# A change to a kernel

A Trainium2 kernel in raw Bass. Each change is traced through the code before it is run; then its result is given, and at the end why.

## The inputs

From the reference program:

~~~python
D_MODEL = 1024
BATCH = 1
SEQ = 512
DEPTH = 2
DEC_BATCH = 1
DEC_SEQ = 512
PAST_LEN = 128
GRID_W = 64
EPS = 1e-6
MLA_HEADS = 8
QK_NOPE = 64
QK_ROPE = 32
V_DIM = 64
Q_LORA = 256
KV_LORA = 256
ROPE_THETA = 10000.0
ATTN_BLOCK = 128
MLA_WIDTH = MLA_HEADS * V_DIM
NA_HEADS = 8
NA_DIM = 64
NA_WIN_H = 8
NA_WIN_W = 16
NA_WIDTH = NA_HEADS * NA_DIM
MIX0_WIDTH = MLA_WIDTH + NA_WIDTH
IN0_SIZES = (Q_LORA, KV_LORA, QK_ROPE, NA_WIDTH, NA_WIDTH, NA_WIDTH, MIX0_WIDTH)
IN0_WIDTH = sum(IN0_SIZES)
ML_HEADS = 4
ML_INNER = 2 * D_MODEL
ML_DIM = ML_INNER // ML_HEADS
ML_CONV = 5
QKV_BLOCK = 4
QKV_NB = ML_INNER // QKV_BLOCK
ML_CHUNK = 128
N_EVEN = (DEPTH + 1) // 2
N_ODD = DEPTH // 2
kernel_name = 'hybrid_mla_natten_mlstm_encoder'
~~~

The reference program's inputs, by name, type and shape:

~~~text
x_prompt: float32 [1, 512, 1024]
x_sample: float32 [1, 512, 1024]
c_prompt: float32 [1, 1024]
c_sample: float32 [1, 1024]
g_norm: float32 [2, 1024]
w_ada: float32 [2, 1024, 3072]
b_ada: float32 [2, 3072]
g_final: float32 [1024]
w_in0: float32 [1, 1024, 3104]
g_qlat: float32 [1, 256]
g_kvlat: float32 [1, 256]
w_uq: float32 [1, 256, 768]
w_ukv: float32 [1, 256, 1024]
na_rpb: float32 [1, 8, 15, 31]
w_out0: float32 [1, 1024, 1024]
w_in1: float32 [1, 1024, 4096]
conv_w: float32 [1, 5, 2048]
conv_b: float32 [1, 2048]
w_q: float32 [1, 512, 4, 4]
w_k: float32 [1, 512, 4, 4]
w_v: float32 [1, 512, 4, 4]
w_gate: float32 [1, 6144, 16]
b_gate: float32 [1, 16]
g_mh: float32 [1, 2048]
skip: float32 [1, 2048]
w_out1: float32 [1, 2048, 1024]
~~~

## The kernel

This version passes the check below. Parts that the changes do not touch are left out, as marked.

~~~python
from collections import namedtuple
import concourse.bass as bass
from concourse import mybir
F32 = mybir.dt.float32
F32R = mybir.dt.float32r
ALU = mybir.AluOpType
ACT = mybir.ActivationFunctionType
AX = mybir.AxisListType
P = 128
D = 1024
T = 512
G = 2
DC = D // P
TM = T // P
EPS = 1e-6
LAT = 256
HEADS = 8
NOPE, ROPE, VD = 64, 32, 64
QK = NOPE + ROPE
NA_D = 64
GRID_W = 64
# ... lines 22 to 32 left out
BLK_W = GRID_W // TM
VA = dict(c=(0, 16), gn=(16, 32), bada=(32, 80), gfin=(80, 88), gq=(88, 90), gkv=(90, 92), convb=(92, 108))
VB = dict(convw=(0, 80), gmh=(80, 96), skip=(96, 112))
# ... lines 36 to 42 stand in the diff
CONST_EARLY = CONST["perm"][0]
FOLD_QKV, FOLD_GATE, FOLD_BIF, FOLD_W = 0, 3 * 64, 3 * 64 + 3 * 16 * 16, 3 * 64 + 3 * 16 * 16 + 2
B_LAT, B_NAQK, B_NAV, B_KR = 0, 4, 12, 16
B_GATE, B_OUT0 = 17, 25
N_ZEARLY = 3
B_ZEARLY, B_XM, B_Z, B_OUT1 = 33, 33 + N_ZEARLY, 49, 65
B_END = 81
# ... lines 50 to 56 stand in the diff
    g_s=16, g_skx=16, g_t=16, g_tr=16, g_u=16, g_v=16, g_vf=16, g_vh=16, g_xh=16, g_xs=16, h_hi=16, h_lo=16, h_scaled=16,
    kr_done=1, lat_add=2, lat_ln=2, lat_ms=2, lat_ready=4, lat_rstd=2, lat_sq=4, ln_done=1, ms_full=2, naqk_hi=8, naqk_lo=8, nav_full=4, nav_out=4,
    nx_add=8, nx_ln=1, nx_ms=1, nx_sq=8, rstd_done=2, sg_done=8, sg_in0=64, sg_in1=64, sg_out0=64, sg_out1=64, shl=0,
# ... lines 60 to 64 left out
def out1_block(b):
    quad, n = divmod(b - B_OUT1, 8)
    return 4 * quad + n % 4, n // 4
def trunk(nc, xs, rows_in, fold_in, w_ada, blocks_in, up_q, up_kv, rpb_pad, const_in, out):
# ... lines 69 to 74 left out
    def sem(name):
        if name not in sems:
            sems[name] = nc.alloc_semaphore(name)
        return sems[name]
# ... lines 79 to 81 left out
    def take(n, at=None):
        lo = free[0] if at is None else at
        if at is None:
            free[0] += (n + 7) // 8 * 8
        assert lo + n <= 53200, (lo, n)
        return nc.alloc_sbuf_tensor_at(f"at_{lo}_{n}", [P, n], F32, offset=arena_at + 4 * lo)[:, :]
    def chunks(ap, w):
        return ap.rearrange("p (c w) -> p c w", w=w)
    def take_r(name, n, at=None):
        lo = free[0] if at is None else at
        if at is None:
            free[0] += n
        assert lo + n <= 53200, (name, lo, n)
        return nc.alloc_sbuf_tensor_at(name, [P, n], F32R, offset=arena_at + 4 * lo)[:, :]
    const = take(CONST_W)
    def cst(name, rows=P):
        a, b = CONST[name]
        return const[0:rows, a:b]
# ... lines 100 to 110 left out
    xT_lo = free[0]
    xT = chunks(take(DC * T), T)
# ... lines 113 to 137 left out
    N0 = W0 + 12 * T
    Q0 = N0 + 24 * T
    K0, V0 = Q0 + 8 * T, Q0 + 16 * T
# ... lines 141 to 143 left out
    kr = take(T)
# ... lines 145 to 148 left out
    assert free[0] <= N0
    uq_r = (chunks(take_r("uq_hi", 2 * 768, at=xT_lo), 768), chunks(take_r("uq_lo", 2 * 768, at=at_uq), 768))
    ukv_r = (chunks(take_r("ukv_hi", 2 * 1024, at=xT_lo + 2 * 768), 1024), chunks(take_r("ukv_lo", 2 * 1024, at=at_ukv), 1024))
    lat_r = (chunks(take_r("lat_hi", 4 * T, at=V0 + 4 * T), T), chunks(take_r("lat_lo", 4 * T, at=at_lat), T))
    up_pieces = [(w[:, k], w_r[0][:, k], w_r[1][:, k]) for w, w_r in ((uq, uq_r), (ukv, ukv_r)) for k in range(2)]
# ... lines 154 to 160 stand in the diff
    sq = chunks(take(2 * T, at=W0 + 4 * T), T)
    naq = pair("naq", N0, N0 + 4 * T, n=4)
    nak = pair("nak", N0 + 8 * T, N0 + 12 * T, n=4)
    def by_token(at):
        return take(4 * T, at=at).rearrange("p (m h d) -> p m h d", m=TM, h=HEADS)
    nav = by_token(N0 + 20 * T)
# ... lines 167 to 174 stand in the diff
    navT = chunks(take(2 * T, at=htmp_lo), T)
    lsq = chunks(take(4 * T, at=N0 + 20 * T), T)
    ada_q = [take(2 * T, at=V0 + n * T) for n in (2, 9)]
    ada_rows = take(T, at=acc_lo)
    nsq = chunks(take(2 * T, at=N0 + 22 * T), T)
    nacc = take(T, at=V0)
    x_next = chunks(take(DC * T, at=V0 + T), T)
    y_rstd = take(T, at=V0)
    lnl = chunks(take(2 * T, at=V0 + 4 * T), T)
    lrs = chunks(take(2 * T, at=V0 + 6 * T), T)
# ... lines 185 to 222 left out
    def ps(n):
        return PS[n // 2][:, n % 2 * T:n % 2 * T + T]
# ... lines 225 to 264 left out
    def ada_add(dve, p):
        dve.wait_ge(sem("ada_T"), p + 1)
        lo = VA["bada"][0] + 2 * DC * p
# ... lines 268 to 270 left out
        dve.tensor_tensor(o, src, bias, ALU.add).then_inc(sem("mod_set"), 1)
# ... lines 272 to 282 left out
    def p_sync(sp):
# ... lines 284 to 286 left out
        for k in range(DC):
            if k == 1:
                sp.dma_start(xT, xs[0]).then_inc(sem("xT_in"), 16)
# ... lines 290 to 337 left out
    def p_scalar(act):
# ... lines 339 to 341 left out
        act.wait_ge(sem("xT_in"), 16)
# ... lines 343 to 347 left out
        for c in range(DC):
            groups[0].act_h(act, 0, 0, h_A, which=(c,))
            if 2 <= c < 2 + IC - F_LATE:
# ... lines 351 to 353 left out
                act.activation(Gt[:, n], b[:, 0:P], ACT.Copy).then_inc(sem("p_kept"), 1)
                act.activation(BDv[:, n], b[:, P:2 * P], ACT.Copy).then_inc(sem("p_kept"), 1)
# ... lines 356 to 416 left out
    def group(g):
        def at(name, n):
            return PER_GROUP[name] * g + n
# ... lines 420 to 427 left out
                act.wait_ge(sem("blk_done"), n - PAIRS + 1)
# ... lines 429 to 481 left out
        def act_h(act, n, l, h, which=range(DC)):
# ... lines 483 to 495 left out
                    last.then_inc(sem("blk_done"), 1)
# ... lines 497 to 501 left out
            last.then_inc(sem("blk_done"), 1)
# ... lines 503 to 508 left out
            last.then_inc(sem("blk_done"), 1)
# ... lines 510 to 573 left out
                        sp.wait_ge(sem("blk_done"), B_END * g + 1)
# ... lines 575 to 591 left out
        def a_gpsimd(pool):
            def latent_squares():
                for n in range(2):
                    pool.wait_ge(sem("lat_sq"), at("lat_sq", 2 * (n + 1)))
                    pool.tensor_tensor(lsq[:, 2 * n], lsq[:, 2 * n], lsq[:, 2 * n + 1], ALU.add).then_inc(sem("lat_add"), 1)
# ... lines 597 to 601 left out
            band = cst("band").rearrange("p (b c) -> p b c", b=2).unsqueeze(2).to_broadcast(parts)
            edge = cst("edge").unsqueeze(2).unsqueeze(3).to_broadcast(parts)
# ... lines 604 to 616 left out
        def a_tensor(pe):
            def token_major(c):
                if c == 0:
                    pe.wait_ge(sem("rstd_done"), at("rstd_done", 1))
                pe.wait_ge(sem("a_dve" if c % 2 else "a_act"), at("a_dve" if c % 2 else "a_act", 2 + c // 2 + 1))
# ... lines 622 to 627 left out
            def bank_free(b):
                if b < B_NAQK:
                    pe.wait_ge(sem("a_dve" if b % 2 else "a_act"), at("a_dve" if b % 2 else "a_act", b // 2 + 1))
                elif b < B_NAV:
                    pe.wait_ge(sem("naqk_lo"), at("naqk_lo", b - B_NAQK + 1))
                elif b < B_KR:
                    pe.wait_ge(sem("a_dve" if b % 2 else "a_act"), at("a_dve" if b % 2 else "a_act", 2 + (b - B_NAV) // 2 + 1))
# ... lines 635 to 638 left out
            for b in range(B_OUT0):
                if b == B_NAQK + 5:
                    for n in range(2):
# ... lines 642 to 644 left out
                        pe.matmul(ps(5 + n), cst("ones"), lsq[:, 2 * n], start=True, stop=True).then_inc(sem("lat_ms"), 1)
# ... lines 646 to 674 left out
        def a_vector(dve):
            for b in range(B_OUT0):
                if b < B_NAQK and b % 2:
                    dve.wait_ge(sem("blk_done"), at("blk_done", b + 1))
                    dve.tensor_copy(lat[:, b], ps(b % 4)).then_inc(sem("a_dve"), 1)
# ... lines 680 to 686 left out
                if B_NAV <= b < B_KR and b % 2:
                    dve.wait_ge(sem("blk_done"), at("blk_done", b + 1))
                    dve.tensor_copy(by_block(navT[:, (b - B_NAV) % 2]), in_blocks(ps(b % 4))).then_inc(sem("a_dve"), 1)
# ... lines 690 to 718 left out
        def a_scalar(act):
            def nav_evict(c):
                act.wait_ge(sem("nav_full"), at("nav_full", c + 1))
                act.activation(nav[:, :, 2 * c:2 * c + 2], ps(7 if c % 2 else 4).rearrange("p (m h d) -> p m h d", m=TM, h=2),
                               ACT.Copy).then_inc(sem("nav_out"), 1)
            for b in range(B_OUT0):
                if b == 3 and g:
                    groups[g - 1].fin_rstd(act, FIN_BANK)
                if b == B_NAQK + 2:
                    for c in range(4):
                        act.wait_ge(sem("a_dve" if c % 2 else "a_act"), at("a_dve" if c % 2 else "a_act", c // 2 + 1))
                        act.activation(lsq[:, c], lat[:, c], ACT.Square).then_inc(sem("lat_sq"), 1)
                if b == B_NAV:
# ... lines 732 to 736 left out
                    for n in range(2):
                        act.wait_ge(sem("lat_ln"), at("lat_ln", n + 1))
                        act.activation(lrs[:, n], lnl[:, n], ACT.Exp, scale=-0.5).then_inc(sem("lat_rstd"), 1)
                if b < B_NAQK and b % 2 == 0:
                    act.wait_ge(sem("blk_done"), at("blk_done", b + 1))
                    act.activation(lat[:, b], ps(b % 4), ACT.Copy).then_inc(sem("a_act"), 1)
                if B_NAQK <= b < B_NAV:
                    n = b - B_NAQK
                    act.wait_ge(sem("blk_done"), at("blk_done", b + 1))
# ... lines 746 to 749 left out
                    else:
                        act.activation(nak[0][:, n - 4], ps(b % 4), ACT.Copy).then_inc(sem("naqk_hi"), 1)
                if B_NAV <= b < B_KR and b % 2 == 0:
                    act.wait_ge(sem("blk_done"), at("blk_done", b + 1))
                    act.activation(by_block(navT[:, (b - B_NAV) % 2]), in_blocks(ps(b % 4)), ACT.Copy).then_inc(sem("a_act"), 1)
                if b == B_KR:
                    act.wait_ge(sem("blk_done"), at("blk_done", b + 1))
                    act.activation(kr[0:2 * ROPE], ps(b % 4)[0:2 * ROPE], ACT.Copy).then_inc(sem("kr_done"), 1)
                if b >= B_GATE:
                    c = b - B_GATE
                    act.wait_ge(sem("blk_done"), at("blk_done", b + 1))
# ... lines 761 to 768 left out
                if B_GATE <= b < B_GATE + 4:
# ... lines 770 to 773 left out
                        else:
                            act.wait_ge(sem("h_scaled"), DC)
                        act.wait_ge(sem("lat_ready"), at("lat_ready", 4))
# ... lines 777 to 841 stand in the diff
                pe.wait_ge(sem("const_in"), 16)
            for n in range(J_END):
                o = b_bank(n)
                if g == 0 and n == TURN_BANK[2] - 4:
# ... lines 846 to 864 stand in the diff
                                     k == 0, k == 1)
                last.then_inc(sem("b_full"), 1)
        HALVES = 2 * HEADS + HEADS
# ... lines 868 to 875 stand in the diff
        GATED_PV = (4, 8, 12, 16, 18, 20, 22, 24)
        def s_bank(j):
            return 2 * (j % 2)
        V_BANK = (6, 7, 5, 6)
        def c_sync(sp):
            def bias(h):
                if h >= 3:
                    sp.wait_ge(sem("c_max"), at("c_max", MLA_END + h - 2))
                sp.dma_start(T2[:, h % 3], t2_masked[h]).then_inc(sem(f"t2_in{h % 3}"), 16)
            def gate(c):
# ... lines 886 to 903 stand in the diff
            gate(7)
        def c_tensor(pe):
# ... lines 906 to 938 stand in the diff
                n = (u - HEADS) // 2
                if j == MLA_END:
                    pe.wait_ge(sem("c_exp"), at("c_exp", j))
                else:
                    pe.wait_ge(sem("c_max"), at("c_max", j))
                for m in range(TM):
                    for s, (a, b) in enumerate(((0, 0), (0, 1), (1, 0))):
                        for e in range(2):
                            r = 64 * e
                            o = ps(s_bank(j + e) + m // 2)[:, 2 * P * (m % 2):2 * P * (m % 2 + 1)]
                            last = pe.matmul(o.rearrange("p (b r c) -> p b r c", b=2, c=BLK_W), naq[a][r:r + 64, n, m * P:(m + 1) * P],
                                             key_cols(nak[b][r:r + 64, n], m), start=(s == 0), stop=(s == 2))
                            if m == TM - 1 and s == 2:
                                last.then_inc(sem("c_s"), 1)
            NEAR = ((3, 0), (0, 0)), ((1, 1), (2, 0)), ((0, 1), (1, 0)), ((2, 1), (3, 1))
            def turn(j):
# ... lines 955 to 961 stand in the diff
                    for s in (2 * q, 2 * q + 1):
                        for e in range(2):
                            col = 2 * P * (s % 2) + P * e
                            m, k = (e, s) if j < MLA_END else (NEAR[s][e][0] // 2, 2 * (NEAR[s][e][0] % 2) + NEAR[s][e][1])
                            last = pe.transpose(ps(4 + q)[:, col:col + P], Pt[:, j % 4, m, k * P:(k + 1) * P], ident)
                    last.then_inc(sem("c_t"), 1)
            def values_of_two(j):
                u, half = attention_pair(j)
                n = u // 2
                if j == 1:
                    pe.wait_ge(sem("b_v"), at("b_v", TM))
                if half == 0 and n >= 2:
                    pe.wait_ge(sem("d_tmp"), at("d_tmp", n - 1))
                pe.wait_ge(sem("c_pa"), at("c_pa", j + 1))
                if u >= HEADS:
                    near_values(j, n)
                    return
                for s in range(TM):
# ... lines 980 to 987 stand in the diff
            def near_values(j, n):
                for s, v in enumerate((0, 2, 1, 3)):
                    if s == 2:
                        pe.wait_ge(sem("c_pd"), at("c_pd", j + 1))
                    for e in range(2):
                        o = ps(6 + n % 2)[64 * e:64 * e + 64]
                        w = nav[:, v, (2 * n + e) % HEADS]
                        if v % 3:
                            parts = [(by_col(o)[:, :, BLK_W * v - HALF_W:BLK_W * v + 3 * HALF_W].rearrange("p r (i c) -> p i r c", c=BLK_W), 0, 2)]
# ... lines 997 to 1035 left out
        def c_vector(dve):
            def lo_o(c):
                dve.wait_ge(sem("d_hi"), at("d_hi", c + 1))
                dve.tensor_tensor(o_D[1][:, c], otmp[c % 2], o_D[0][:, c].bitcast(F32), ALU.subtract).then_inc(sem("d_o"), 1)
            def gate(c):
# ... lines 1041 to 1044 left out
                dve.tensor_tensor(otmp[c % 2], ps(6 + c % 2), sg0[:, c % 2], ALU.mult).then_inc(sem("d_tmp"), 1)
            for i in range(HALVES + 7):
# ... lines 1047 to 1050 left out
                if i < HALVES:
                    u, half = attention_pair(i)
                    dve.wait_ge(sem("c_s"), at("c_s", i + 1))
# ... lines 1054 to 1056 left out
                    else:
# ... lines 1058 to 1060 left out
                        for m in range(TM):
                            lo, wrap = 2 * P * (m % 2), 2 * P * (m // (TM - 1))
# ... lines 1063 to 1071 left out
                if i in GATED and i > MLA_END:
                    gate(GATED.index(i))
                if LT <= i < HALVES + LT:
# ... lines 1075 to 1077 left out
                        dve.wait_ge(sem("c_pv"), at("c_pv", j - 3))
                    dve.tensor_copy(PT[j % 4][:, T:2 * T], ps(5)).then_inc(sem("c_pd"), 1)
        def c_scalar(act):
# ... lines 1081 to 1088 stand in the diff
                    act.wait_ge(sem("d_tmp"), at("d_tmp", c + 1))
                    act.activation(o_D[0][:, c], otmp[c % 2], ACT.Copy).then_inc(sem("d_hi"), 1)
                if 1 <= i < TM:
                    latent_evict(i)
                if LT <= i < HALVES + LT:
# ... lines 1094 to 1097 left out
                    act.activation(PT[j % 4][:, 0:T], ps(4), ACT.Copy).then_inc(sem("c_pa"), 1)
                if i < HALVES:
                    u = attention_pair(i)[0]
                    act.wait_ge(sem("c_max"), at("c_max", i + 1))
                    if i == 3:
                        act.wait_ge(sem("b_vf"), at("b_vf", TM))
                    if i >= 4:
                        act.wait_ge(sem("c_t"), at("c_t", 2 * (i - 3)))
                    for m, n in enumerate(range(stats(i).start, stats(i).stop)):
                        if u < HEADS:
                            last = act.activation(Pt[:, i % 4, m], ps(s_bank(i) + m), ACT.Exp, bias=nmx[:, n:n + 1],
                                                  accum_out=rsum[:, n:n + 1])
                        else:
                            near = Pt[:, i % 4, m // 2, 2 * P * (m % 2):2 * P * (m % 2 + 1)]
# ... lines 1112 to 1125 stand in the diff
                    p = chunks(Pt[:, j % 4].rearrange("p u t -> p (u t)"), w)[:, m]
                    last = pool.tensor_scalar(p, p, rinv[:, n:n + 1], 1.0, ALU.mult, ALU.mult)
                last.then_inc(sem("c_nrm"), 1)
        MS_BANK, BIAS_BANK, Z_BANK = 7, 2, (0, 1, 3)
        def out0(pe, j, k):
# ... lines 1131 to 1141 left out
            if k == DC - 1:
                last.then_inc(sem("blk_done"), 1)
        def d_tensor(pe):
            for c in range(N_ZEARLY):
# ... lines 1146 to 1161 left out
                last.then_inc(sem("blk_done"), 1)
        def d_vector(dve):
            if g == 0:
                dve.wait_ge(sem("shl"), at("shl", 1))
                dve.tensor_tensor(shl[:, :, G:2 * G], mod[:, 1, 0:DC, :], shl[:, :, 0:G].bitcast(F32), ALU.subtract).then_inc(sem("shl"), 1)
# ... lines 1167 to 1173 stand in the diff
                    dve_split(dve, B_OUT0 + j + PAIRS)
                dve.wait_ge(sem("y_hi"), at("y_hi", j + 1))
                dve.scalar_tensor_tensor(y_E[1][:, j], xT[:, j], scl[:, 1, j, g:g + 1], y_E[0][:, j].bitcast(F32),
                                         ALU.mult, ALU.subtract).then_inc(sem("y_lo"), 1)
            dve_split(dve, B_OUT0 + DC - 1 + PAIRS)
        def d_scalar(act):
            for j in range(DC):
# ... lines 1181 to 1183 left out
                act.activation(y_E[0][:, j], xT[:, j], ACT.Copy, scale=scl[:, 1, j, g:g + 1]).then_inc(sem("y_hi"), 1)
                if j >= 2:
                    act.wait_ge(sem("sq_added"), at("sq_added", j - 1))
                act.activation(sq[:, j % 2], xT[:, j], ACT.Square).then_inc(sem("sq_done"), 1)
            act_split(act, B_OUT0 + DC - 1 + PAIRS)
        def d_sync(sp):
            stream_weights(sp, B_ZEARLY)
            sp.wait_ge(sem("x_upd"), at("x_upd", DC))
            sp.dma_start(x_kept, xT.rearrange("p c w -> p (c w)")).then_inc(sem("x_out"), 16)
# ... lines 1193 to 1205 left out
        def pe_first_two(pe):
            for e, part in ((0, range(6)), (1, range(4)), (0, (6, 7)), (1, range(4, DC))):
# ... lines 1208 to 1213 left out
                if k == DC - 1:
                    last.then_inc(sem("blk_done"), 1)
        def act_up(act):
            act.wait_ge(sem("ms_full"), at("ms_full", 1))
            act.activation(rstd, ps(MS_BANK), ACT.Ln, bias=cst("eps"), scale=1.0 / D).then_inc(sem("ln_done"), 1)
            act.wait_ge(sem("ln_done"), at("ln_done", 1))
            act.activation(rstd, rstd, ACT.Exp, scale=-0.5).then_inc(sem("rstd_done"), 1)
# ... lines 1221 to 1229 left out
            for c in range(IC):
                act.wait_ge(sem("blk_done"), at("blk_done", B_XM + c + 1))
                act.activation(xm[:, c], up_bank(c), ACT.Copy).then_inc(sem("e_xm"), 1)
# ... lines 1233 to 1244 left out
        def dve_up(dve):
# ... lines 1246 to 1248 left out
            if g == 0:
                dve.wait_ge(sem("blk_done"), at("blk_done", B_XM))
                parts = ps(BIAS_BANK)[:, 0:2 * N_ZEARLY * G].rearrange("p (e s r) -> p e r s", s=2, r=G)
                dve.tensor_reduce(zb.rearrange("p (e r) -> p e r", r=G), parts, AX.X, ALU.add).then_inc(sem("z_bias"), 1)
            def early_z(c):
                dve.wait_ge(sem("blk_done"), at("blk_done", B_ZEARLY + c + 1))
                if c >= 2:
                    dve.wait_ge(sem(f"z_out{c % 2}"), at(f"z_out{c % 2}", 16 * (c // 2)))
                dve.tensor_tensor(sz[:, c % 2], ps(Z_BANK[c]), rstd, ALU.mult).then_inc(sem("z_norm"), 1)
            for c in range(2):
                early_z(c)
            for c in range(IC):
# ... lines 1261 to 1267 left out
                dve.tensor_scalar(y, src, vb("convw", 2 * IC + c), None, ALU.mult).then_inc(sem("e_conv"), 1)
                for n, t in enumerate((0, 1, 3, 4)):
                    d = t - 2
                    lo, hi = max(0, -d), T - max(0, d)
                    dve.wait_ge(sem("e_conv"), at("e_conv", TAPS * c + n + 1))
                    dve.scalar_tensor_tensor(y[:, lo:hi], src[:, lo + d:hi + d], vb("convw", t * IC + c),
                                             y[:, lo:hi], ALU.mult, ALU.add).then_inc(sem("e_conv"), 1)
# ... lines 1275 to 1285 left out
        def pe_gate_sum(pe):
            pe.wait_ge(sem("f_sc"), at("f_sc", 1))
            pe.matmul(ps(GATE_BANK)[0:40], cst("sel"), gate_part, start=True, stop=True).then_inc(sem("f_pe"), 1)
# ... lines 1289 to 1292 left out
        def e_sync(sp):
# ... lines 1294 to 1338 left out
            if g + 1 < G:
                sp.dma_start(x_next, xs[g + 1]).then_inc(sem("xn_in"), 16)
            z_back(3, (0, 1))
            sp.dma_start(xT.rearrange("p c w -> p (c w)"), x_kept).then_inc(sem("x_back"), 16)
# ... lines 1343 to 1413 left out
        def e_tensor(pe):
# ... lines 1415 to 1496 left out
            def out1(b):
                j, half = out1_block(b)
# ... lines 1499 to 1508 left out
                last.then_inc(sem("blk_done"), 1)
# ... lines 1510 to 1548 left out
        def e_scalar(act):
# ... lines 1550 to 1561 left out
            def decay(h, i):
# ... lines 1563 to 1568 left out
                for d in range(2):
# ... lines 1570 to 1573 left out
                    lo, hi = (0, i * P) if d == 0 else ((i + 1) * P, T)
                    if hi > lo:
                        act.activation(sl[:, lo:hi], Abc[:, d, lo:hi], ACT.Exp, bias=a).then_inc(sem("g_D"), 1)
            def normalise(h, m):
                act.wait_ge(sem("g_rs"), at("g_rs", 4 * h + m + 1))
                act.activation(xm[:, h * HC + m], ps(4 + m), ACT.Identity, bias=hrs[:, 4 + m:5 + m],
                               scale=hrs[:, m:m + 1]).then_inc(sem("g_hn"), 1)
# ... lines 1581 to 1596 left out
                act.wait_ge(sem("blk_done"), at("blk_done", B_Z + c + 1))
# ... lines 1598 to 1645 left out
            for b in range(B_TAIL + 1, B_END):
# ... lines 1647 to 1662 left out
                j, half = out1_block(b)
# ... lines 1664 to 1670 left out
        def e_vector(dve):
# ... lines 1672 to 1704 left out
            def gate_columns():
                dve.wait_ge(sem("f_pe"), at("f_pe", 3))
                src = ps(GATE_BANK)[:, 0:64].rearrange("p (m k r) -> p m k r", m=4, k=2)
                dve.tensor_scalar(cols[:, :, 0], src[:, :, 0], -1.0, None, ALU.mult).then_inc(sem("f_colc"), 1)
# ... lines 1709 to 1719 left out
            def weights(h, i):
# ... lines 1721 to 1724 left out
                for d in range(2):
                    lo, hi = reach(d, i)
                    dve.scalar_tensor_tensor(sl[d][:, lo:hi], ps(i)[:, lo:hi], ML_D ** -0.5, sl[d][:, lo:hi],
                                             ALU.mult, ALU.mult, accum_out=den[:, i, d:d + 1]).then_inc(sem("g_P"), 1)
# ... lines 1729 to 1737 left out
                lo, hi = i * P, (i + 1) * P
# ... lines 1739 to 1742 left out
                dve.scalar_tensor_tensor(Pn[:, i, lo:hi], sl[1][:, lo:hi], r[:, 1:2], Pn[:, i, lo:hi],
                                         ALU.mult, ALU.add).then_inc(sem("g_Pn"), 1)
# ... lines 1745 to 1826 left out
            for b in range(B_TAIL + 2, B_END):
# ... lines 1828 to 1833 left out
                j, half = out1_block(b)
                if half:
                    dve.wait_ge(sem("blk_done"), at("blk_done", b + 1))
                    dve.scalar_tensor_tensor(xT[:, j], ps(j), mod[:, 1, 16 + j, g:g + 1], xT[:, j],
                                             ALU.mult, ALU.add).then_inc(sem("x_upd"), 1)
# ... lines 1839 to 1880 left out
def constants():
    import numpy as np
    c = np.zeros((P, CONST_W), np.float32)
    def put(name, v, rows=P):
        a, b = CONST[name]
        c[0:rows, a:b] = v
    put("ident", np.eye(P))
    perm = np.zeros((P, P))
    for b in range(0, P, 32):
        for m in range(16):
# ... lines 1891 to 1897 stand in the diff
    put("cos", np.tile(np.cos(ang).T, (8, 1)))
    put("sin", np.tile(np.sin(ang).T, (8, 1)))
    s, t = np.arange(P)[:, None], np.arange(P)[None, :]
    put("dmf", np.where(t < s, -NEG, 0.0))
    put("dmb", np.where(t > s, -NEG, 0.0))
    col, key = np.arange(P)[:, None] % BLK_W, np.arange(2 * BLK_W)[None, :]
    put("band", np.where((key >= col) & (key < col + WIN_W), 0.0, NEG))
    put("edge", np.where(col // HALF_W == np.arange(2)[None, :], 0.0, NEG))
    put("blk", (np.arange(P)[:, None] // 4 == np.arange(32)[None, :]).astype(np.float32))
# ... lines 1907 to 1911 left out
    sel = np.zeros((P, 40), np.float32)
# ... lines 1913 to 1919 left out
def vectors(a):
    import numpy as np
    rows = np.zeros((2 * P, P), np.float32)
    def put(at, v):
        v = v.reshape(-1, P)
        rows[at:at + len(v)] = v
# ... lines 1926 to 1932 left out
def blocks(w_in0, w_out0, w_in1, w_out1):
# ... lines 1934 to 1937 left out
    for b in range(B_END):
# ... lines 1939 to 1954 left out
        else:
            j, half = out1_block(b)
# ... lines 1957 to 1999 left out
~~~

## The check

Each version is built for the chip and then run in the instruction-level simulator with its race detector on. The run must end, and the outputs must be finite and agree with the reference within bounds. A version can fail by a data race, a semaphore race, a deadlock, NaN or inf, wrong values, a read of memory that it has not written, or a refusal by the build. The simulator fills memory that was never written with NaN and refuses most reads of bytes that still belong to an earlier tile.

## Change 1, to the kernel above

~~~diff
--- before.py
+++ after.py
@@ -36,7 +36,7 @@
 CONST = {}
 _at = 0
 for _n, _w in (("ident", P), ("blk", 32), ("ones", P), ("mf", 1), ("mb", 1), ("eps", 1), ("one", 1), ("mhalf", 1), ("pad", 3),
-               ("perm", P), ("cos", T), ("sin", T), ("dmf", P), ("dmb", P), ("band", 2 * BLK_W), ("edge", 2), ("sel", 40), ("krsum", 2 * ROPE)):
+               ("perm", P), ("cos", T), ("sin", T), ("dmf", P), ("dmb", P), ("band", 2 * BLK_W), ("edge", 2), ("sel", 40), ("krsum", 2 * P)):
     CONST[_n] = (_at, _at + _w)
     _at += _w
 CONST_W = _at
@@ -50,7 +50,7 @@
 SLOTS = 3
 PAIRS = 2
 PER_GROUP = dict(
-    a_act=4, a_dve=4, b_act=10, b_full=13, b_kn=4, b_kn_act=4, b_kpe=1, b_kpes=7, b_qr=4, b_qr_act=4, b_rs=1, b_kt=1, b_t0=2, b_t1=3, b_v=4, b_vf=4, blk_done=81,
+    a_act=4, a_dve=4, b_act=21, b_full=14, b_dve=22, b_pool=4, b_v=4, b_vf=4, blk_done=81,
     c_exp=24, c_max=24, c_nrm=24, c_pa=24, c_pd=24, c_pv=24, c_ri=24, c_s=24, c_t=48, d_hi=8, d_o=8, d_tmp=8, e_conv=80, e_xc=16,
     e_xm=16, f_colc=2, f_dve=10, f_pe=3, f_row=4, f_sc=4, fin_ms=1, fin_rs=1, fin_y=8, g_Am=8, g_D=56, g_P=32, g_Pn=16,
     g_ab=128, g_ar=16, g_dve=80, g_fac=32, g_hn=16, g_kf=16, g_kh=16, g_kk=16, g_mv=16, g_num=16, g_ph=16, g_pt=16, g_rs=16,
@@ -154,7 +154,8 @@
     up_pieces += [(lat[:, c], lat_r[0][:, c], lat_r[1][:, c]) for c in range(4)]
     Pt = take(8 * T, at=W0).rearrange("p (s u t) -> p s u t", s=4, t=T)
     T2 = chunks(take(3 * T, at=W0 + 8 * T), T)
-    PT = [take(2 * T, at=at) for at in (V0 + 4 * T, V0 + 6 * T, N0 + 16 * T, N0 + 18 * T)]
+    PT_two = [take(4 * T, at=at) for at in (V0 + 4 * T, N0 + 16 * T)]
+    PT = [PT_two[n // 2][:, 2 * T * (n % 2):2 * T * (n % 2 + 1)] for n in range(4)]
     sg_new = chunks(take(2 * T, at=V0), T)
     sg0 = chunks(take(2 * T, at=htmp_lo), T)
     otmp = [take(T, at=rstd_lo), take(T, at=acc_lo)]
@@ -167,8 +168,11 @@
     vmla = by_token(V0)
     T2raw = chunks(take(T, at=N0 + 16 * T), T // 2)
     T2new = chunks(take(2 * T, at=N0 + 17 * T), T)
-    qcat = chunks(take(8 * T, at=Q0), T)
-    kcat = chunks(take(8 * T, at=K0), T)
+    q_plain = take_r("q_plain", 8 * T, at=Q0).rearrange("p (n s t) -> p s n t", s=2, t=T)
+    k_plain = take_r("k_plain", 8 * T, at=K0).rearrange("p (n s t) -> p s n t", s=2, t=T)
+    q_turned = [take_r(f"q_turned{n}", T, at=xT_lo + (n if n < 3 else 7) * T) for n in range(4)]
+    k_turned = take_r("k_turned", 2 * T, at=V0 + 8 * T + 192).rearrange("p (s t) -> p s t", s=2)
+    t_hi = chunks(take_r("t_hi", 2 * T, at=N0 + 16 * T), T)
     t0 = chunks(take(3 * T, at=V0), T)
     t1 = chunks(take(3 * T, at=N0 + 16 * T), T)
     qpe = chunks(take(2 * T, at=htmp_lo), T)
@@ -777,65 +781,114 @@
                     for n in (b - B_GATE, b - B_GATE + 4):
                         act.activation(up_pieces[n][1], up_pieces[n][0], ACT.Copy).then_inc(sem("up_hi"), 1)
         QS = QK ** -0.5
-        J_KR, J_QPE, J_QN, J_QR, J_KN, J_END = 0, 1, 3, 7, 9, 13
+        J_KR, J_QPE, J_QR, J_KN, J_END = 0, 2, 6, 10, 14
+        J_QN = (4, 5, 8, 9)
+        B_ACT = ("qpe0", "qpe1", "kp", "qn0", "qn1", "qn2", "th0", "qn3", "r0", "r1", "kn0", "r2", "r3", "kn1", "th1",
+                 "kn2", "r4", "r5", "kn3", "r6", "r7")
+        B_DVE = ("kt", "kr", "ks", "qn0", "kp", "qn1", "t1_0", "t1_1", "qn2", "qn3", "r0", "r1", "kn0", "r2", "kn1", "r3",
+                 "kn2", "r4", "kn3", "r5", "r6", "r7")
+        def by_act(name):
+            return at("b_act", B_ACT.index(name) + 1)
+        def by_dve(name):
+            return at("b_dve", B_DVE.index(name) + 1)
         def b_bank(n):
             return ps((n + 4) % 8 if n < 8 else n - 8)
         def b_scalar(act):
+            def q_hi(p):
+                act.wait_ge(sem("b_full"), at("b_full", J_QN[p] + 1))
+                act.activation(q_plain[:, 0, p], b_bank(J_QN[p]), ACT.Copy, scale=QS).then_inc(sem("b_act"), 1)
+            def k_hi(p):
+                act.wait_ge(sem("b_full"), at("b_full", J_KN + p + 1))
+                act.activation(k_plain[:, 0, p], b_bank(J_KN + p), ACT.Copy).then_inc(sem("b_act"), 1)
+            def rounded(k):
+                act.wait_ge(sem("b_pool"), at("b_pool", 3 + k))
+                act.activation(t_hi[:, k], t0[:, k], ACT.Copy).then_inc(sem("b_act"), 1)
+            def turned_hi(h):
+                n, e = divmod(h, 2)
+                lo = 32 * (h % 4)
+                act.activation(q_turned[n][64 * e:64 * e + 32], t0[lo:lo + 32, h // 4], ACT.Copy).then_inc(sem("b_act"), 1)
             act.preload_act_table_set("natural_log_exp_and_others")
             for n in range(2):
                 act.wait_ge(sem("b_full"), at("b_full", J_QPE + n + 1))
                 act.activation(qpe[:, n], b_bank(J_QPE + n), ACT.Copy, scale=QS).then_inc(sem("b_act"), 1)
-            for p in range(4):
-                act.wait_ge(sem("b_full"), at("b_full", J_QN + p + 1))
-                for e in range(2):
-                    act.activation(qcat[0:64, 2 * p + e], b_bank(J_QN + p)[64 * e:64 * e + 64], ACT.Copy, scale=QS)\
-                        .then_inc(sem("b_act"), 1)
-            act.wait_ge(sem("b_rs"), at("b_rs", 1))
-            for h in range(4, HEADS):
+            act.wait_ge(sem("b_dve"), by_dve("ks"))
+            act.activation(k_turned[:, 0], t0[:, 2], ACT.Copy).then_inc(sem("b_act"), 1)
+            q_hi(0)
+            q_hi(1)
+            q_hi(2)
+            rounded(0)
+            q_hi(3)
+            turned_hi(0)
+            turned_hi(1)
+            k_hi(0)
+            turned_hi(2)
+            turned_hi(3)
+            k_hi(1)
+            rounded(1)
+            k_hi(2)
+            turned_hi(4)
+            turned_hi(5)
+            k_hi(3)
+            turned_hi(6)
+            turned_hi(7)
+        def b_vector(dve):
+            def q_lo(p):
+                dve.wait_ge(sem("b_act"), by_act(f"qn{p}"))
+                dve.scalar_tensor_tensor(q_plain[:, 1, p], b_bank(J_QN[p]), QS, q_plain[:, 0, p].bitcast(F32),
+                                         ALU.mult, ALU.subtract).then_inc(sem("b_dve"), 1)
+            def k_lo(p):
+                dve.wait_ge(sem("b_act"), by_act(f"kn{p}"))
+                dve.tensor_tensor(k_plain[:, 1, p], b_bank(J_KN + p), k_plain[:, 0, p].bitcast(F32), ALU.subtract)\
+                    .then_inc(sem("b_dve"), 1)
+            def turned_lo(h):
+                n, e = divmod(h, 2)
                 lo = 32 * (h % 4)
-                act.activation(qcat[64:96, h], t0[lo:lo + 32, 1], ACT.Copy).then_inc(sem("b_qr_act"), 1)
-            for p in range(2, 4):
-                act.wait_ge(sem("b_full"), at("b_full", J_KN + p + 1))
-                for e in range(2):
-                    act.activation(kcat[0:64, 2 * p + e], b_bank(J_KN + p)[64 * e:64 * e + 64], ACT.Copy).then_inc(sem("b_kn_act"), 1)
-        def b_vector(dve):
+                dve.wait_ge(sem("b_act"), by_act(f"th{h // 4}"))
+                dve.tensor_tensor(q_turned[n][64 * e + 32:64 * e + 64], t0[lo:lo + 32, h // 4],
+                                  t_hi[lo:lo + 32, h // 4].bitcast(F32), ALU.subtract).then_inc(sem("b_dve"), 1)
+            def sines(k):
+                dve.wait_ge(sem("b_full"), at("b_full", J_QR + k + 1))
+                dve.tensor_tensor(t1[:, k], b_bank(J_QR + k), cst("sin"), ALU.mult).then_inc(sem("b_dve"), 1)
             if g == 0:
                 dve.wait_ge(sem("const_in"), 16)
                 dve.wait_ge(sem("t2_out"), 16 * HEADS)
-            dve.wait_ge(sem("b_full"), at("b_full", J_KR + 1))
+            dve.wait_ge(sem("b_full"), at("b_full", J_KR + 2))
             for n in range(2):
                 dve.wait_ge(sem(f"sg_out{n}"), at(f"sg_out{n}", 16 * (DC // 2)))
-            dve.tensor_tensor(t0[0:ROPE, 2], b_bank(J_KR)[ROPE:2 * ROPE], cst("cos")[ROPE:2 * ROPE], ALU.mult).then_inc(sem("b_kt"), 1)
-            dve.tensor_tensor(t1[0:ROPE, 2], b_bank(J_KR)[0:ROPE], cst("sin", ROPE), ALU.mult).then_inc(sem("b_t1"), 1)
-            dve.wait_ge(sem("b_t1"), at("b_t1", 1))
-            dve.wait_ge(sem("b_kt"), at("b_kt", 1))
-            dve.tensor_tensor(kcat[64:96, 0], t0[0:32, 2], t1[0:32, 2], ALU.add).then_inc(sem("b_kpe"), 1)
-            for k in range(2):
-                dve.wait_ge(sem("b_full"), at("b_full", J_QR + k + 1))
-                dve.tensor_tensor(t1[:, k], b_bank(J_QR + k), cst("sin"), ALU.mult).then_inc(sem("b_t1"), 1)
-                dve.wait_ge(sem("b_t1"), at("b_t1", 2 + k))
-                dve.wait_ge(sem("b_t0"), at("b_t0", 1 + k))
-                if k:
-                    dve.tensor_tensor(t0[:, 1], t0[:, 1], t1[:, 1], ALU.add).then_inc(sem("b_rs"), 1)
-                else:
-                    for h in range(4):
-                        lo = 32 * h
-                        dve.tensor_tensor(qcat[64:96, h], t0[lo:lo + 32, 0], t1[lo:lo + 32, 0], ALU.add).then_inc(sem("b_qr"), 1)
-            for p in range(2):
-                dve.wait_ge(sem("b_full"), at("b_full", J_KN + p + 1))
-                for e in range(2):
-                    dve.tensor_copy(kcat[0:64, 2 * p + e], b_bank(J_KN + p)[64 * e:64 * e + 64])\
-                        .then_inc(sem("b_kn"), 1)
+            dve.tensor_tensor(t0[:, 2], b_bank(J_KR + 1), cst("cos"), ALU.mult).then_inc(sem("b_dve"), 1)
+            dve.tensor_tensor(t1[:, 2], b_bank(J_KR), cst("sin"), ALU.mult).then_inc(sem("b_dve"), 1)
+            dve.wait_ge(sem("b_dve"), by_dve("kr"))
+            dve.tensor_tensor(t0[:, 2], t0[:, 2], t1[:, 2], ALU.add).then_inc(sem("b_dve"), 1)
+            q_lo(0)
+            dve.wait_ge(sem("b_act"), by_act("kp"))
+            dve.tensor_tensor(k_turned[:, 1], t0[:, 2], k_turned[:, 0].bitcast(F32), ALU.subtract).then_inc(sem("b_dve"), 1)
+            q_lo(1)
+            sines(0)
+            sines(1)
+            q_lo(2)
+            q_lo(3)
+            turned_lo(0)
+            turned_lo(1)
+            k_lo(0)
+            turned_lo(2)
+            k_lo(1)
+            turned_lo(3)
+            k_lo(2)
+            turned_lo(4)
+            k_lo(3)
+            turned_lo(5)
+            turned_lo(6)
+            turned_lo(7)
         def b_gpsimd(pool):
             for n in range(2):
                 pool.wait_ge(sem(f"sg_out{n}"), at(f"sg_out{n}", 16 * (DC // 2)))
             for k in range(2):
-                pool.wait_ge(sem("b_act"), at("b_act", k + 1))
-                pool.tensor_tensor(t0[:, k], qpe[:, k], cst("cos"), ALU.mult).then_inc(sem("b_t0"), 1)
-            pool.wait_ge(sem("b_t0"), at("b_t0", 2))
-            pool.wait_ge(sem("b_kpe"), at("b_kpe", 1))
-            for h in range(1, HEADS):
-                pool.tensor_copy(kcat[64:96, h], kcat[64:96, 0]).then_inc(sem("b_kpes"), 1)
+                pool.wait_ge(sem("b_act"), by_act(f"qpe{k}"))
+                pool.tensor_tensor(t0[:, k], qpe[:, k], cst("cos"), ALU.mult).then_inc(sem("b_pool"), 1)
+            for k in range(2):
+                pool.wait_ge(sem("b_pool"), at("b_pool", 1 + k))
+                pool.wait_ge(sem("b_dve"), by_dve(f"t1_{k}"))
+                pool.tensor_tensor(t0[:, k], t0[:, k], t1[:, k], ALU.add).then_inc(sem("b_pool"), 1)
         def b_tensor(pe):
             pe.wait_ge(sem("up_lo"), at("up_lo", 8))
             if g == 0:
@@ -846,19 +899,19 @@
                     pe.wait_ge(sem("mod_set"), 5)
                 if n == 4:
                     pe.wait_ge(sem("sg_done"), at("sg_done", DC))
-                if 8 <= n < 11:
-                    pe.wait_ge(sem("b_act"), at("b_act", 2 + 2 * (n - 4 - J_QN + 1)))
-                elif n == 11:
-                    pe.wait_ge(sem("b_t1"), at("b_t1", 2))
+                if n in (8, 9):
+                    pe.wait_ge(sem("b_dve"), by_dve(f"qn{n - 8}"))
+                elif n in (10, 11):
+                    pe.wait_ge(sem("b_dve"), by_dve(f"t1_{n - 10}"))
                 elif n == 12:
-                    pe.wait_ge(sem("b_t1"), at("b_t1", 1))
-                if n == J_KR:
-                    last = pe.matmul(o[0:2 * ROPE], cst("krsum", 2 * ROPE), kr[0:2 * ROPE], start=True, stop=True)
-                elif J_QR <= n < J_KN:
-                    pe.wait_ge(sem("b_act"), at("b_act", n - J_QR + 1))
+                    pe.wait_ge(sem("b_dve"), by_dve("kr"))
+                if n < J_QPE:
+                    last = pe.matmul(o, cst("krsum", 2 * ROPE)[:, P * n:P * (n + 1)], kr[0:2 * ROPE], start=True, stop=True)
+                elif J_QR <= n < J_QR + 2:
+                    pe.wait_ge(sem("b_act"), by_act(f"qpe{n - J_QR}"))
                     last = pe.matmul(o, cst("perm"), qpe[:, n - J_QR], start=True, stop=True)
                 else:
-                    w, lo, c = (uq_r, 512 + (n - J_QPE) * P, 0) if n < J_QN else (uq_r, (n - J_QN) * P, 0) if n < J_QR \
+                    w, lo, c = (uq_r, J_QN.index(n) * P, 0) if n in J_QN else (uq_r, 512 + (n - J_QPE) * P, 0) if n < J_QR \
                         else (ukv_r, (n - J_KN) * P, 2)
                     for k in range(2):
                         last = three(pe, o, (w[0][:, k, lo:lo + P], w[1][:, k, lo:lo + P]), (lat_r[0][:, c + k], lat_r[1][:, c + k]),
@@ -868,8 +921,7 @@
         def attention_pair(j):
             if j >= MLA_END:
                 return HEADS + j - MLA_END, 0
-            quad, e = divmod(j, 2)
-            return 2 * (quad // 2) + e, quad % 2
+            return 2 * (j // TM), j // 2 % 2
         LT, LV, LO = 3, 4, 5
         MLA_END = 2 * HEADS
         GATED = (8, 12, 16, 21, 23, 24, 26, 28)
@@ -886,18 +938,20 @@
                 if c >= 2:
                     sp.wait_ge(sem("d_tmp"), at("d_tmp", c - 1))
                 sp.dma_start(sg0[:, c % 2], sg_kept[c]).then_inc(sem(f"sg_in{c % 2}"), 16)
-            sp.wait_ge(sem("b_rs"), at("b_rs", 1))
+            sp.wait_ge(sem("b_pool"), at("b_pool", 4))
             for c in range(2):
                 gate(c)
             sp.wait_ge(sem("b_full"), at("b_full", J_END))
             sp.wait_ge(sem("b_v"), at("b_v", TM))
             for h in range(3):
                 bias(h)
-            sp.dma_start(xT, xs[g]).then_inc(sem("xT_in"), 16)
+            sp.dma_start(xT[:, 3:7], xs[g][:, 3:7]).then_inc(sem("xT_in"), 16)
             for c in range(2, 5):
                 gate(c)
-            for h in range(3, 7):
+            sp.wait_ge(sem("c_s"), at("c_s", MLA_END))
+            for h, c in zip(range(3, 7), (0, 1, 2, 7)):
                 bias(h)
+                sp.dma_start(xT[:, c], xs[g][:, c]).then_inc(sem("xT_in"), 16)
             gate(5)
             bias(7)
             gate(6)
@@ -906,33 +960,38 @@
             def latent_values(m):
                 if m == 3:
                     pe.wait_ge(sem("b_v"), at("b_v", 1))
-                elif m < 2:
-                    pe.wait_ge(sem("b_act"), at("b_act", (2, 4)[m]))
+                elif m == 2:
+                    pe.wait_ge(sem("b_dve"), by_dve("kn3"))
+                else:
+                    pe.wait_ge(sem("b_act"), by_act(f"qpe{m}"))
                 tok = slice(m * P, (m + 1) * P)
                 for k in range(2):
                     last = three(pe, ps(V_BANK[m]), (lat_r[0][:, 2 + k, tok], lat_r[1][:, 2 + k, tok]),
                                  (ukv_r[0][:, k, 512:1024], ukv_r[1][:, k, 512:1024]), k == 0, k == 1)
                 last.then_inc(sem("b_vf"), 1)
             def score_pair(j):
-                u, half = attention_pair(j)
+                n, m = divmod(j, TM)
                 if j == 0:
-                    pe.wait_ge(sem("b_qr"), at("b_qr", 4))
-                    pe.wait_ge(sem("b_kpes"), at("b_kpes", HEADS - 1))
-                    pe.wait_ge(sem("b_act"), at("b_act", 2 + HEADS))
-                if j == 1:
-                    pe.wait_ge(sem("b_kn"), at("b_kn", 4))
-                    pe.wait_ge(sem("b_kn_act"), at("b_kn_act", 2))
-                if u >= 4:
-                    pe.wait_ge(sem("b_qr_act"), at("b_qr_act", u - 3))
-                if half == 0:
-                    done = "b_kn" if u < 4 else "b_kn_act"
-                    pe.wait_ge(sem(done), at(done, u % 4 // 2 * 2 + 2))
+                    pe.wait_ge(sem("b_dve"), by_dve("qn3"))
+                    pe.wait_ge(sem("b_dve"), by_dve("kp"))
+                elif j == 1:
+                    pe.wait_ge(sem("b_dve"), by_dve("kn1"))
+                if m == 0:
+                    pe.wait_ge(sem("b_act"), by_act(f"r{2 * n + 1}"))
+                    pe.wait_ge(sem("b_dve"), by_dve(f"r{2 * n + 1}"))
+                    pe.wait_ge(sem("b_act"), by_act(f"kn{n}"))
+                    pe.wait_ge(sem("b_dve"), by_dve(f"kn{n}"))
                 if j >= 2:
                     pe.wait_ge(sem("c_exp"), at("c_exp", j - 1))
-                for e in range(2):
-                    m = 2 * half + e
-                    last = pe.matmul(ps(s_bank(j) + e), qcat[0:QK, u, m * P:(m + 1) * P], kcat[0:QK, u],
-                                     start=True, stop=True)
+                tok = slice(m * P, (m + 1) * P)
+                for s, (a, b) in enumerate(((0, 0), (1, 0), (0, 1))):
+                    for e in range(2):
+                        r = slice(64 * e, 64 * e + 64)
+                        pe.matmul(ps(s_bank(j) + e), q_plain[r, a, n, tok], k_plain[r, b, n], start=(s == 0), stop=False)
+                for s in range(2):
+                    for e in range(2):
+                        r = slice(64 * e, 64 * e + 64)
+                        last = pe.matmul(ps(s_bank(j) + e), q_turned[n][r, tok], k_turned[r, s], start=False, stop=(s == 1))
                 last.then_inc(sem("c_s"), 1)
             def score_quad(j):
                 u, half = attention_pair(j)
@@ -955,7 +1014,7 @@
                 pe.wait_ge(sem("c_nrm"), at("c_nrm", j + 1))
                 for q in range(2):
                     if j == 0:
-                        pe.wait_ge(sem("b_kn_act"), at("b_kn_act", 4))
+                        pe.wait_ge(sem("b_dve"), by_dve("kn3"))
                         pe.wait_ge(sem("b_v"), at("b_v", 3))
                     if j >= 1:
                         pe.wait_ge(sem("c_pd" if q else "c_pa"), at("c_pd" if q else "c_pa", j))
@@ -980,8 +1039,9 @@
                     if s == 2:
                         pe.wait_ge(sem("c_pd"), at("c_pd", j + 1))
                     for e in range(2):
-                        last = pe.matmul(ps(6 + n % 2)[64 * e:64 * e + 64, 2 * P * half:2 * P * half + 2 * P],
-                                         vmla[:, s, 2 * n + e], PT[(j - 1 + e) % 4][:, 2 * P * s:2 * P * s + 2 * P],
+                        o = ps(6 + n % 2)[64 * e:64 * e + 64, 2 * P * half:2 * P * half + 2 * P]
+                        two = PT_two[j // 2 % 2].rearrange("p (u s e q) -> p s e u q", u=2, s=TM, e=2)[:, s, e]
+                        last = pe.matmul(o.rearrange("p (u q) -> p u q", u=2), vmla[:, s, 2 * n + e], two,
                                          start=(s == 0), stop=(s == TM - 1))
                         if s == TM - 1:
                             last.then_inc(sem("c_pv"), 1)
@@ -1081,8 +1141,6 @@
             def latent_evict(m):
                 act.wait_ge(sem("b_vf"), at("b_vf", m + 1))
                 act.activation(vmla[:, m], ps(V_BANK[m]).rearrange("p (h d) -> p h d", d=VD), ACT.Copy).then_inc(sem("b_v"), 1)
-            act.wait_ge(sem("b_qr"), at("b_qr", 4))
-            act.wait_ge(sem("b_qr_act"), at("b_qr_act", 4))
             for i in range(HALVES + LO + 1):
                 if i - 1 in GATED:
                     c = GATED.index(i - 1)
@@ -1112,14 +1170,13 @@
                             last = act.activation(near, near, ACT.Exp, bias=nmx[:, n:n + 1], scale=-1.0, accum_out=rsum[:, n:n + 1])
                     last.then_inc(sem("c_exp"), 1)
                 if i == 0:
+                    act.wait_ge(sem("b_dve"), by_dve("r7"))
                     latent_evict(0)
                 if g == 0 and i == TM:
                     act.wait_ge(sem("mod_set"), MOD_SET)
                     act.activation(shl[:, :, 0:G], mod[:, 1, 0:DC, :], ACT.Copy).then_inc(sem("shl"), 1)
         def c_gpsimd(pool):
             for j in range(HALVES):
-                if j == 0:
-                    pool.wait_ge(sem("b_kpes"), at("b_kpes", HEADS - 1))
                 pool.wait_ge(sem("c_ri"), at("c_ri", j + 1))
                 w = T if j < MLA_END else T // 2
                 for m, n in enumerate(range(stats(j).start, stats(j).stop)):
@@ -1167,7 +1224,7 @@
             for j in range(DC):
                 dve.wait_ge(sem("blk_done"), at("blk_done", B_OUT0 + j + 1))
                 if j == 0:
-                    dve.wait_ge(sem("xT_in"), 16 + 16 * (g + 1))
+                    dve.wait_ge(sem("xT_in"), 16 + 5 * 16 * (g + 1))
                 dve.scalar_tensor_tensor(xT[:, j], ps(j % 4), mod[:, 0, 16 + j, g:g + 1], xT[:, j], ALU.mult, ALU.add)\
                     .then_inc(sem("x_upd"), 1)
                 if j < DC - 1:
@@ -1891,7 +1948,7 @@
             perm[b + m + 16, b + m] = -1.0
             perm[b + m, b + m + 16] = 1.0
     put("perm", perm)
-    put("krsum", np.concatenate([np.tile(perm[0:ROPE, 0:ROPE], (2, 1)), np.tile(np.eye(ROPE), (2, 1))], axis=1), 2 * ROPE)
+    put("krsum", np.concatenate([np.tile(perm[0:ROPE, 0:ROPE], (2, 4)), np.tile(np.eye(ROPE), (2, 4))], axis=1), 2 * ROPE)
     put("ones", 1.0)
     inv = (np.float32(1.0) / (np.float32(10000.0) ** (np.arange(0, ROPE, 2, dtype=np.float32) / np.float32(ROPE)))).astype(np.float32)
     ang = (np.arange(T, dtype=np.float32)[:, None] * inv[None, :]).astype(np.float32)
~~~

### Trace

**1. Hunks in order.**
- `krsum` widens from 64 to `2 * P` = 256 words.
- `PER_GROUP`: `b_act=21`, `b_full=14`, `b_dve=22`, `b_pool=4`; the old `b_qr`, `b_kn`, `b_kpes`, `b_rs` family is removed.
- `PT` becomes halves of two 4T buffers, `PT_two`.
- `qcat`/`kcat` become `q_plain`, `k_plain`, `q_turned`, `k_turned`, `t_hi`.
- Phase b is rewritten on ACT, DVE, Pool and PE, with 14 bank jobs.
- `attention_pair` now returns an even head and a half.
- `c_sync` splits the `xT` reload into five DMAs.
- `score_pair` uses split operands; the `turn` wait, the `values_of_two` operand, and the ACT and Pool waits change.
- `xT_in` threshold becomes `16 + 5 * 16 * (g + 1)`.
- `krsum` contents are tiled four times.

**2. Constants and space.** `CONST_W` was 1842 (rounded to 1848) and becomes 2034 (rounded to 2040), so the arena shifts by 192 words. `k_turned` ends at V0+10T+192, below the existing `ada_q` end at V0+11T. W0 is left out, so the total against 53200 cannot be formed. `krsum` is [64, 256]: `np.tile(...,(2, 4))` gives 64x128 twice. n=0 applies perm and is multiplied by `sin`; n=1 applies the identity and is multiplied by `cos`. This matches the old pairing, now on all four 32-row blocks.

**3. Do the counts match issue order?** ACT issues qpe0, qpe1, kp, qn0, qn1, qn2, th0, qn3, r0, r1, kn0, r2, r3, kn1, th1, kn2, r4, r5, kn3, r6, r7: 21, in `B_ACT`'s order. DVE issues kt, kr, ks, qn0, kp, qn1, t1_0, t1_1, qn2, qn3, r0, r1, kn0, r2, kn1, r3, kn2, r4, kn3, r5, r6, r7: 22, equal to `B_DVE`. Pool gives 4. Each of these semaphores has one incrementing engine, so a count names one instruction.

**4. Phase b banks.** Jobs 0..7 use banks 4,5,6,7,0,1,2,3; jobs 8..13 use 0..5.
- n=8 and 9 reuse the banks of jobs 4 and 5, and wait on DVE `qn0`, `qn1`, which follow ACT's reads.
- n=10 and 11 wait for `t1_0`, `t1_1`.
- n=12 waits for `kr`; `kt` is earlier in the count, which also frees bank 5 for n=13.

`J_QN.index(n) * P` maps 4,5,8,9 to columns 0,128,256,384; jobs 2 and 3 map to 512 and 640. Every reuse has its reader awaited.

**5. Can phase b deadlock?** ACT `kp` waits for DVE `ks`, which needs jobs 0 and 1. PE's job 8 needs DVE `qn0`, behind ACT `qn0`, which needs job 4. Pool's third add needs `t1_0` from job 6, already before job 8. ACT `qn2` needs job 8 and precedes `th0`; `th0` needs Pool, not job 9. Jobs 10..13 need only t1 and kr. No cycle forms.

**6. Aliases.** `t_hi[k]` lies on `t1[k]`. `rounded(k)` waits for `b_pool` 3+k, the add that reads `t1[k]`.

`q_turned[0..2]` lies on `uq_hi` (xT_lo to +3T). `turned_hi(0)` follows `q_hi(3)`, which waits for `b_full` 10, so the last use of `uq_hi` (job 9) is complete. `turned_lo(0)` follows DVE's `qn3`, behind the same event.

`q_turned[3]` occupies xT chunk 7, formerly untouched here. In group 0, ACT had already waited `sem("h_scaled"), DC`. Group 1's corresponding wait is left out.

`k_turned` overlaps `ada_q[1]` and the end of `x_next`. The last reads of `ada_q` are in unprinted lines. The old code already wrote `t0[:, 2]` over `ada_q[0]` at this phase, which suggests but does not prove that the staging is finished.

**7. Rotary values.** `q_turned` holds hi in rows 64e..64e+31 and lo in the next 32. `k_turned` repeats the key in every 32-row block. Thus s=0 adds (hi+lo)·k_hi and s=1 adds (hi+lo)·k_lo. The plain products are hi·hi, lo·hi and hi·lo. Reading `t0` at 32(h%4) and writing at 64e uses aligned 32-row blocks; DVE's two SBUF inputs share their start, as the Trainium skill requires against the mixed-quadrant hang.

**8. Scores.** j=0 is pair 0, token block 0; j=7 is pair 1, block 3; j=15 is pair 3, block 3. Heads e=0,1 use different row tiles and different banks, so neither clears the other's accumulation bits. j=0's banks 0,1 wait for `qn3`; j=1's banks 2,3 for `kn1`; later pairs wait for `c_exp`. At each m==0 both halves of k and both heads' rotary parts are awaited.

**9. Transposed probabilities.** Slot e of `Pt` is now a head. PT column 2P·s+P·e agrees with `(u s e q)`. For j=1, `PT_two[0]` supplies blocks 0,1 and columns 0..255. For j=3, `PT_two[1]` supplies blocks 2,3. For j=15, `15//2%2`=1 selects slots 2,3.

Does reuse race? DVE's `c_pv` wait at j=4 asks for `j - 3` = 1. The first increment follows e=0, whereas the e=1 matmul of values 1 now also reads PT[0]. This wait alone is too weak. However, the copies of slot 4 take `ps(4)`/`ps(5)` after turn 4, signalled by `c_t`. By LT=3 and LV=4, turn 4 is at trip 7 and values 1 at trip 5; even LO=5 puts it at 6. The Trainium skill states that matmuls complete in program order, so `c_t` covers the e=1 reads. The dispatch lines are left out, but any slot between LV and LO orders it.

**10. Values memory.** `latent_evict(0)` overwrites `t0`; the added `by_dve("r7")` covers DVE, and ACT's own reads precede. V_BANK 6, 7, 5, 6 wait on `qpe0`, `qpe1`, `kn3` and `b_v` 1. `sg0` over `qpe` waits for `b_pool` 4, which follows both the cosine products and, through t1, the perm matmuls. The removed `c_gpsimd` wait was for Pool's own copies into `kcat`, now gone; Pool still waits `c_ri`.

**11. xT reload.** Chunks 3..6 equal `ukv_hi`, free once `b_v` reaches TM. Chunks 0,1,2,7 hold `q_turned`, free after `c_s` reaches 16. Five DMAs add 80: group 0 needs 96 and group 1 needs 176, the full totals, so partial completions cannot satisfy the wait. On SP, gate 4 needs only `d_tmp` 3, and `c_s` 16 precedes bias 3's own wait; no cycle arises.

**12. Weighing.** No fault follows from the printed lines. The riskiest access is e=1's read of `PT_two` under the old `c_pv` count, closed by turn 4's `c_t` behind the values on PE. Remaining risk lies in unprinted space, the `k_turned` bytes, and chunk 7 in group 1. The forecast is a pass.

Verdict before the run: it passes the check (chance of passing: 77 in 100).

### Result

The version failed with a data race.

~~~text
RaceCondition: Single-core race (core 0)
WRITE(at_47544_2048_103) without proper synchronization with prior op READ(at_47544_1536_114) which is Activation instruction #123, but this WRITE is only synchronized with Activation instructions through #122.
Prior Instruction I-10230 : ACT Activation out=[dt.float32r@q_turned3_111_set:[[512, 32], [1, 512]]] in=[dt.float32@at_47544_1536_114_set+98816:[[1536, 32], [1, 512]], 0, 1, 0] func=ActivationFunctionType.Copy  update:S[b_act]++1
Current Instruction I-10239 : ACT Activation wait:S[b_vf]>=2 out=[dt.float32@at_47544_2048_103_set+512:[[2048, 128], [1, 512]]] in=[dt.float32@ps3_set+512:[[1024, 128], [1, 512]], 0, 1, 0] func=ActivationFunctionType.Copy  update:S[b_v]++1
~~~

## Trying a fix

The prior READ, ACT #123, is `turned_hi(6)`: its offset 98816 is 64 * 1536 + 512, so it reads `t0[64:96, 1]` into `q_turned3`. The current WRITE is `latent_evict(1)` into `vmla[:, 1]`, the same bytes at V0+T. The new wait for `by_dve("r7")` reaches back only to ACT's `kn3`, #122, which DVE awaited before `k_lo(3)`; `turned_lo(6)` and `turned_lo(7)` wait for `th1`. So `r6` and `r7` on ACT are uncovered; program order alone does not complete them. The change set this off by deleting `b_qr_act` 4 at the head of `c_scalar` without a successor. A repair must make ACT await its own `r7`, count 21. Beside the DVE wait, before the first eviction, one wait covers both reads. The other printed overwrites of `t0` and `t_hi` have ordered readers.

~~~diff
--- before.py
+++ after.py
@@ -1172,4 +1172,5 @@
                 if i == 0:
                     act.wait_ge(sem("b_dve"), by_dve("r7"))
+                    act.wait_ge(sem("b_act"), by_act("r7"))
                     latent_evict(0)
                 if g == 0 and i == TM:
~~~

`by_act("r7")` is 21 per group, the last `b_act` increment, and ACT has issued it before `c_scalar` starts, so the wait cannot deadlock. It orders `turned_hi(6)` and `turned_hi(7)` before every `latent_evict`. No count or address changes. What remains is a second fault hidden behind the first: the `PT_two` reuse after turn 4, `k_turned` or chunk 7 in group 1, or values. The printed waits close the first; the others rest partly on left-out lines. Chance of passing: 80 in 100.

The patched version passed the check.

The pass confirms that ACT's own count 21 orders `r6` and `r7` before `latent_evict(1)`, and that no further fault shows under the check; the patched version was not run on a chip. The patch cures the fault. The try's "The printed waits close the first" says too much: that `turn(4)` follows values 1 on PE, and that the copies wait for `c_t`, stands in lines that are left out. So does the dispatch that puts `b_scalar` before `c_scalar`. The try's "must" is too strong as well: a wait on another engine's increment, itself ordered after ACT's `r7`, would also do. The wait stands one eviction earlier than needed: `latent_evict(0)` overwrites only `t0[:, 0]`, so a place just before `latent_evict(1)` would leave the first eviction free. All parts of the change stay.

## Why change 1 failed

The rule, from the message: issue order on Activation does not count; a later write to bytes that an earlier instruction read must be ordered after that read's completion, by a wait or an explicit drain. Before the change, the self-wait on `b_qr_act` 4 at the head of `c_scalar` did this.

Harm on a chip was not run and is not settled. The Trainium skill calls ScalarE's queue strict FIFO, and it reports same-engine reads after writes that were measured stale. The pair here is a write after a read. Since `r7`, the exponentials and `latent_evict(0)` come between, harm looks unlikely.

The trace in hindsight. Step 10 went wrong: "the added `by_dve("r7")` covers DVE, and ACT's own reads precede." It took program order on ACT for completion, which the checker does not grant without a wait or an explicit drain. It also looked only at `latent_evict(0)`, whose slot `t0[:, 0]` is read by `r0` to `r3`; the next eviction takes the slot that `r4` to `r7` read.

The diff showed the fault, so step 12's "No fault follows from the printed lines" is false as well. Two `c_scalar` waits are deleted, and the semaphore of one, `b_qr_act`, was incremented only by ACT. A self-wait without a successor was the sign to follow.

Step 5 speaks of "Pool's third add"; Pool has two adds, and its third instruction is the first of them. The `c_pv` count that step 9 called too weak alone stands unchanged in the patched version, which the simulator accepted.

To carry over. When a change deletes a wait on a semaphore that the same engine increments, find which later writes reuse bytes that the engine read or wrote, and which later reads take bytes that it wrote. Then trace the remaining waits back to see the last of its own instructions they prove complete.
